# A change to a kernel

A Trainium2 kernel in Tile. Each change is traced through the code before it is run; then its result is given, and at the end why.

## The inputs

From the reference program:

~~~python
D_MODEL = 1024
BATCH = 1
SEQ = 512
DEPTH = 1
CHUNK = 64
MAX_STREAM_CHUNKS = 64
POOL_WINDOWS = (2, 4, 8, 16)
POOL_GROUPS = len(POOL_WINDOWS)
D_POOL = D_MODEL // 2
POOL_GW = D_POOL // POOL_GROUPS
D_CONV = D_MODEL // 2
CONV_WIDTH = 31
N_HEADS = 8
QK_NOPE = 64
QK_ROPE = 32
V_HEAD = 64
Q_LORA = 384
KV_LORA = 256
ROPE_THETA = 10000.0
Q_BLOCK = 128
N_BRANCH = 3
OFF_CONV = D_POOL
OFF_Q = OFF_CONV + 2 * D_CONV
OFF_KV = OFF_Q + Q_LORA
OFF_KR = OFF_KV + KV_LORA
OFF_GATE = OFF_KR + QK_ROPE
D_IN = OFF_GATE + N_BRANCH * D_MODEL
IN_SPLITS = (OFF_CONV, OFF_Q, OFF_KV, OFF_KR, OFF_GATE)
N_EXPERTS = 16
N_GROUPS = 4
EXPERTS_PER_GROUP = N_EXPERTS // N_GROUPS
TOPK_GROUPS = 1
TOP_K = 2
D_EXPERT = 512
MOE_BLOCK = 128
D_PLE = 256
DEEPNORM_ALPHA = (2 * DEPTH) ** 0.25
DEEPNORM_BETA = (8 * DEPTH) ** -0.25
LN_EPS = 1e-5
RMS_EPS = 1e-6
kernel_name = 'hybrid_pool_conv_mla_moe_deepnorm'
~~~

The reference program's inputs, by name, type and shape:

~~~text
x: float32 [1, 512, 1024]
p: float32 [1, 1, 512, 256]
positions: int32 [1, 512]
ln_in_g: float32 [1024]
ln_in_b: float32 [1024]
w_in: float32 [1, 1024, 5280]
b_gate: float32 [1, 3, 1024]
pool_w: float32 [1, 4, 128, 128]
pool_scale: float32 [1, 512]
pool_proj: float32 [1, 512, 1024]
conv_dw: float32 [1, 31, 512]
conv_b: float32 [1, 512]
conv_ln_g: float32 [1, 512]
conv_ln_b: float32 [1, 512]
conv_proj: float32 [1, 512, 1024]
q_norm_g: float32 [1, 384]
w_uq: float32 [1, 384, 768]
kv_norm_g: float32 [1, 256]
w_ukv: float32 [1, 256, 1024]
mla_proj: float32 [1, 512, 1024]
w_out: float32 [1, 1024, 1024]
ln1_g: float32 [1, 1024]
ln1_b: float32 [1, 1024]
w_router: float32 [1024, 16]
router_bias: float32 [16]
exp_w_up: float32 [1, 16, 1024, 1024]
exp_w_down: float32 [1, 16, 512, 1024]
ple_proj: float32 [1, 256, 1024]
ple_gate: float32 [1, 1024, 1024]
ln2_g: float32 [1, 1024]
ln2_b: float32 [1, 1024]
~~~

## The kernel

This version passes the check below. Parts that the changes do not touch are left out, as marked.

~~~python
import itertools
import math
from collections import deque
from contextlib import ExitStack
import concourse.bass as bass
import concourse.tile as tile
from concourse import mybir
from concourse._compat import with_exitstack
from concourse.masks import make_identity
F32 = mybir.dt.float32
F32R = mybir.dt.float32r
BF = mybir.dt.bfloat16
I32 = mybir.dt.int32
AF = mybir.ActivationFunctionType
OP = mybir.AluOpType
# ... lines 16 to 18 left out
P = 128
T = 512
D = 1024
KD = D // P
NT = T // P
NH = 8
E = 16
F = 512
CW = 31
ALPHA = 2.0 ** 0.25
LN_EPS = 1e-5
RMS_EPS = 1e-6
OFF_CONV = 512
# ... lines 32 to 38 stand in the diff
NR = 8
NS = 7
NR2 = 6
NR3 = 3
# ... lines 43 to 53 stand in the diff
def trunk_kernel(ctx: ExitStack, tc: tile.TileContext, a, out, dbg=None):
    nc = tc.nc
    dbg = dbg or {}
    def pool(stack, name, side="left", **kw):
        return stack.enter_context(tc.tile_pool(name=name, bufs=1, side=side, reuse_waits="tile", **kw))
    const = pool(ctx, "const")
    small = pool(ctx, "small")
# ... lines 61 to 67 stand in the diff
    h_d = dram.tile([T, D], F32, name="h_d")
    h1_d = dram.tile([T, D], F32, name="h1_d")
    mg_d = dram.tile([D, T], F32, name="mg_d")
    th_d = dram.tile([D, T], F32, name="th_d")
    acc_d = dram.tile([T + P, D], F32, name="acc_d")
    def unit(name, shape, dt=F32R):
        return gen.tile([P] + list(shape), dt, name=name, tag="u", bufs=NU)
    def punit(name, shape, dt=F32R):
        return pers.tile([P] + list(shape), dt, name=name, tag="v", bufs=NV)
    def runit(name, shape, dt=F32R):
        return right.tile([P] + list(shape), dt, name=name, tag="r", bufs=NR)
    def wide(name, n=T, dt=F32):
        return gen.tile([P, n], dt, name=name, tag="s", bufs=NS)
    def keep2k(name, n=T, dt=F32):
        return gen.tile([P, n], dt, name=name, tag="zc", bufs=6)
    def tiny(name, n, bufs=3, dt=F32):
        return small.tile([P, n], dt, name=name, bufs=bufs)
    def acc(name):
        return psum.tile([P, 512], F32, name=name, tag="acc", bufs=4)
    def trp(name, dt=F32):
        return psum.tile([P, 512], dt, name=name, tag="tr", bufs=2)
# ... lines 89 to 94 left out
    def wsrc(v, off, ld, nk, ncol):
        return bass.AP(tensor=v.tensor, offset=v.offset + off, ap=[[ld, P], [P * ld, nk], [1, ncol]])
    last_dve = [None]
    def split(raw, hi, lo, scale=None):
        if scale is None:
            nc.scalar.activation(hi, raw, AF.Copy)
            last_dve[0] = nc.vector.tensor_tensor(out=lo, in0=raw, in1=hi.bitcast(F32), op=OP.subtract)
        else:
            nc.scalar.activation(hi, raw, AF.Copy, scale=scale)
            last_dve[0] = nc.vector.scalar_tensor_tensor(out=lo, in0=raw, scalar=scale, in1=hi.bitcast(F32),
                                           op0=OP.mult, op1=OP.subtract)
    def mm3(o, lhs, rhs, first, last):
        nc.tensor.matmul(o, lhs[0], rhs[0], start=first, stop=False)
        nc.tensor.matmul(o, lhs[0], rhs[1], start=False, stop=False)
        nc.tensor.matmul(o, lhs[1], rhs[0], start=False, stop=last)
    ALL = slice(None)
    def pair(hl, *idx):
        return hl[0][idx], hl[1][idx]
    chunks = []
    ready, hls = {}, {}
    def want(key, name, off, ld, nk, ncol, alloc=None, gains=None):
        chunks.append((key, name, off, ld, nk, ncol, alloc, gains))
    raws = {}
    pg_hl = None
    emitted = [0]
    def raw_tile(key, shape):
        return gen.tile([P] + shape, F32, name="raw", tag="raw", bufs=3)
    def next_hl(nk, ncol):
        return [ring.tile([P, nk, ncol], F32R, name=n, tag=n, bufs=3) for n in ("whi", "wlo")]
    def emit_raw(i=None, alloc=None):
        i = len(raws) if i is None else i
        key, name, off, ld, nk, ncol = chunks[i][:6]
        pad = E if key[:2] == ("pg", 0) else 0
        raw = (alloc or raw_tile)(i, [nk, pad + ncol])
        if pad:
            nc.sync.dma_start(raw[:, :, :E], wsrc(a["w_router"], key[2] * 4 * P * E, E, nk, E))
        nc.sync.dma_start(raw[:, :, pad:], wsrc(a[name], off, ld, nk, ncol))
        raws[i] = raw
    def emit_chunk():
        i = emitted[0]
        emitted[0] += 1
        key, alloc, gains = chunks[i][0], chunks[i][6], chunks[i][7]
# ... lines 137 to 139 left out
        nk, ncol = raw.shape[1:]
# ... lines 141 to 153 left out
        ready[key] = hls[i] = hl
    def take(key, ahead=2):
        i = next(i for i, c in enumerate(chunks) if c[0] == key)
        while emitted[0] < min(i + 1 + ahead, half_chunks):
            emit_chunk()
        while len(raws) < min(i + 4, half_chunks):
            emit_raw()
        return ready.pop(key)
    def junk(n):
        return gen.tile([P, D], BF, name="jk", tag="fa", bufs=1)[:, :n]
    def layer_stats(x, n):
        s1 = tiny("s1", 1)
        jk = junk(n)
        nc.scalar.activation(jk, x, AF.Copy, accum_out=s1)
        nm = tiny("nm", 1)
# ... lines 169 to 172 left out
        ve = tiny("ve", 1)
        nc.vector.tensor_scalar(ve, s2, 1.0 / n, LN_EPS, op0=OP.mult, op1=OP.add)
        rs = tiny("rs", 1)
# ... lines 176 to 182 left out
    def load_gb(g, b, alloc, queue=nc.sync):
        r = []
        for n, v in (("lng", g), ("lnb", b)):
            t = alloc(n, [D], F32)
            queue.dma_start(t, bcast(v, 0, D))
            r.append(t)
        return r
# ... lines 190 to 198 left out
    for ch in '0g1b':
        if ch in "01":
            load_x(int(ch))
        else:
            t = punit("ln" + ch, [D], F32)
            nc.sync.dma_start(t, bcast(a["ln_in_" + ch], 0, D))
            gb_in.append(t)
    zb = wide("zb", dt=BF)
    nc.gpsimd.memset(zb, 0.0)
    ident = const.tile([P, P], F32, name="ident")
    make_identity(nc, ident)
    def spin(n):
        if n:
            o = acc("spin")
            for i in range(n):
                nc.tensor.matmul(o, zb[:, :P], zb, start=True, stop=True)
    W = [int(w) for w in '21,1'.split(',')]
    spin(W[0])
    mhalf = const.tile([P, 8], F32, name="mhalf")
    nc.vector.memset(mhalf, -0.5)
    warm = small.tile([P, 1], F32, name="warm", bufs=1)
    nc.scalar.activation(warm, mhalf[:, :1], AF.Copy)
    for m in range(4):
        for i, key in enumerate(("ca", "cg")):
            alloc = (lambda nk, nc_: [runit(f"wc{s}", [nk, nc_]) for s in range(2)]) if 3 <= 2 * m + i < 6 else None
            want((key, m), "w_in", OFF_CONV + 512 * i + P * m, D_IN, KD, P, alloc=alloc)
    for q in range(4):
        want(("lq", q), "w_in", OFF_Q + 2 * q * P * D_IN, D_IN, 2, 384,
             alloc=lambda nk, nc_: [punit(f"wlq{s}", [nk, nc_]) for s in range(2)])
    for q in range(3):
        want(("lk", q), "w_in", OFF_Q + 384 + 3 * q * P * D_IN, D_IN, min(3, KD - 3 * q), 288,
             alloc=lambda nk, nc_: [runit(f"wlk{s}", [nk, nc_]) for s in range(2)])
    def want_qkv(hf):
        want(("uq", hf, 0), "w_uq", 384 * hf, 768, 2, 384, gains=[("q_norm_g", 0), ("q_norm_g", 1)])
        want(("uq", hf, 1), "w_uq", 384 * hf + 2 * P * 768, 768, 1, 384, gains=[("q_norm_g", 2)])
# ... lines 234 to 237 left out
        want(("ukv", hf), "w_ukv", 512 * hf, D, 2, 512, gains=[("kv_norm_g", 0), ("kv_norm_g", 1)])
    EARLY = ['p2', 'q']
    def want_gate(br, m):
        want(("gl", br, m), "w_in", OFF_GATE + br * D + P * m, D_IN, KD, P)
# ... lines 242 to 250 left out
    def want_gates(br, proj):
        n = (len(EARLY), len(EARLY1), 0)[br]
        for m in range(KD):
            if m + n < KD:
                want_gate(br, m + n)
            if proj and m % 2 == 0:
                want(("pj", br, m // 2), proj, P * m, D, 4, 256)
    for m in range(4):
        want(("pu", m), "w_in", P * m, D_IN, KD, P)
        want_early(f"p{m}")
    want_qkv(0)
    want_early("k")
    want(("pw",), "pool_w", 0, P, 4, P)
    want_early("w")
    want_gates(0, "pool_proj")
    want_qkv(1)
    want_early1("k")
    want_gates(1, None)
    want_gates(2, "mla_proj")
    for m in range(0, KD, 2):
        want(("pj", 1, m // 2), "conv_proj", P * m, D, 4, 256)
    half_chunks = len(chunks)
# ... lines 273 to 282 stand in the diff
        for q in range(nk):
            want((part, e, n, q), {"xu": "exp_w_up", "xd": "exp_w_down"}[part],
                 e * 2 * nk * P * D + 2 * q * P * D + 512 * n, D, 2, 512)
    def want_down(e):
        for n in range(2):
            want_expert("xd", e, n)
    want_ple(0)
    want_ple(1)
    for n in range(2):
        want_expert("xu", 0, n)
# ... lines 293 to 304 stand in the diff
        else:
            load_x(int(ch))
    def new_T(name, alloc):
        return [[alloc(f"{name}{s}{q}", [2, T]) for q in range(KD // 2)] for s in range(2)]
    def kT_of(hl, k, cols):
        return hl[0][k // 2][:, k % 2, cols], hl[1][k // 2][:, k % 2, cols]
    def transpose_split(src, tt, hl, banks):
        for q in range(4):
            pp = banks[q]("tp")
            for k in range(2):
                nc.tensor.transpose(pp[:, sl(k)], src[:, sl(2 * q + k)], ident)
            split(pp[:, :256].rearrange("p (k c) -> p k c", k=2), hl[0][q][:, :, sl(tt)], hl[1][q][:, :, sl(tt)])
    def w_in_tile(o, w, cols=ALL):
        for k in range(KD):
            mm3(o[:, cols], pair(w, ALL, k, ALL), kT_of(hT, k, cols), k == 0, k == KD - 1)
    first = {}
    def spare(name):
        return psum.tile([P, 512], F32, name=name, tag="sc", bufs=2)
    PM = 1
    def start(n):
        for _ in range(n):
            i = len(first)
            key = chunks[i][0]
            ps = acc("c0") if i < 4 else spare("c0")
            w = take(key, 0)
# ... lines 330 to 333 left out
            for i, (u, v) in enumerate(((0, 0), (0, 1), (1, 0))):
                for k in range(KD):
                    nc.tensor.matmul(ps[:, :256], w[u][:, k, :], kT_of(hT, k, sl(0, 256))[v],
                                     start=i + k == 0, stop=i + k == KD + 1)
# ... lines 338 to 340 left out
    banks = {0: (trp, trp, spare, spare), 1: (acc, acc, trp, trp), 2: (trp, trp, spare, spare), 3: (trp,) * 4}
    for w in 's0 a00 s1 a10 a11 a01 h0 h1 T0 S1 T1 s2 c0 a20 c1 a21 s3 h2 a30 a31 T2 h3 T3 c2'.split():
        tt = int(w[1])
        if w[0] == "s":
            st[tt] = layer_stats(xt[tt], D)
# ... lines 346 to 349 left out
        elif w[0] == "T":
# ... lines 351 to 357 left out
    zs = [keep2k(f"z{m}", CW - 1 + T) for m in range(4)]
# ... lines 359 to 387 left out
    def vcol(name, i, half=False):
# ... lines 389 to 423 left out
    for m in range(4):
        pa = conv_tile(("ca", m))
        pg = conv_tile(("cg", m))
        th = wide("th")
        nc.scalar.activation(th, pg, AF.Tanh, scale=0.5)
# ... lines 429 to 431 left out
    def conv_norm():
        nrm = []
        for tt in range(NT):
# ... lines 435 to 437 left out
            nm, rs = layer_stats(pp, T)
# ... lines 439 to 444 left out
        for m in range(4):
# ... lines 446 to 448 left out
            th = wide("th")
# ... lines 450 to 469 left out
    for tt in range(NT):
# ... lines 471 to 507 left out
    nc.gpsimd.iota(rcnt, pattern=[[1, 16]], base=1, channel_multiplier=0,
                   allow_small_or_imprecise_dtypes=True)
# ... lines 510 to 542 left out
    for tt in range(NT):
# ... lines 544 to 547 left out
    def gate(br, m):
        ps = acc("gl")
        w_in_tile(ps, take(("gl", br, m)))
        th = wide("th")
        nc.scalar.activation(th, ps, AF.Tanh, scale=0.5, bias=vcol("b_gate", br * KD + m, True))
# ... lines 553 to 604 left out
        for tt in range(NT):
# ... lines 606 to 646 left out
        for tt in range(NT):
# ... lines 648 to 662 left out
    def attend(t, h, qp):
# ... lines 664 to 669 left out
            fas[h // 2] = gen.tile([P, T], F32, name="fa", tag="fa", bufs=1)
        fa = fas[h // 2]
        nk = 2 * qp + 2
# ... lines 673 to 675 left out
        for qb in (2 * qp, 2 * qp + 1):
            n = P * (qb + 1)
            nn = max(n, 256)
            ps = psum.tile([P, 512], F32, name="sc", tag="sc", bufs=2)
# ... lines 680 to 687 left out
            rs = tiny("rsm", 1)
# ... lines 689 to 697 left out
        po = psum.tile([P, 512], F32, name="po", tag="sc", bufs=2)
# ... lines 699 to 704 left out
        nc.vector.tensor_tensor(out=fa[pb:pb + 64, sl(qp, 256)], in0=po[0:64, :256], in1=tm[pb:pb + 64], op=OP.add)
        if j == 1 and qp == 1:
            i = h // 2
            if i % 2 == 0:
                att[i // 2] = [runit(f"att{s}", [2, T]) for s in range(2)]
            split(fa, att[i // 2][0][:, i % 2, :], att[i // 2][1][:, i % 2, :])
    mT = []
    wp = {}
    def project(br, m, src, th, part):
        if m % 2 == 0:
            wp[br] = take(("pj", br, m // 2))
        py = acc("y")
        for k in range(4):
            mm3(py, pair(wp[br], ALL, k, sl(m % 2)), (src(0, k), src(1, k)), k == 0, k == 3)
        nc.vector.scalar_tensor_tensor(out=th, in0=th, scalar=1.0, in1=py, op0=OP.add, op1=OP.mult)
        if part:
            pt_ = wide("part")
            nc.gpsimd.dma_start(pt_, mg_d[sl(m), :])
            nc.vector.tensor_tensor(out=th, in0=th, in1=pt_, op=OP.add)
# ... lines 724 to 729 left out
    pw = take(("pw",), 0)
# ... lines 731 to 733 left out
    for m in range(KD):
        attend(t0, m // 2, m % 2)
        if m + len(EARLY) < KD:
            ths[m + len(EARLY)] = gate(0, m + len(EARLY))
        th = ths[m]
        project(0, m, lambda s, k: pm[s][k // 2][:, k % 2, :], th, False)
        nc.gpsimd.dma_start(mg_d[sl(m), :], th)
# ... lines 741 to 743 left out
    for m in range(KD):
        attend(t1, 4 + m // 2, m % 2)
        if m + len(EARLY1) < KD:
            gate1(m + len(EARLY1))
        tap(TN[3][m])
    for m in range(KD):
        th = gate(2, m)
        project(2, m, lambda s, k: att[k // 2][s][:, k % 2, :], th, True)
        nc.gpsimd.dma_start(mg_d[sl(m), :], th)
# ... lines 753 to 760 left out
    mT = new_T("mT", runit)
    for m in range(KD):
        th = wide("thc")
        nc.gpsimd.dma_start(th, th_d[sl(m), :])
        project(1, m, lambda s, k: cvh[s][k // 2][:, k % 2, :], th, True)
        hi, lo = kT_of(mT, m, ALL)
        nc.scalar.activation(hi, th, AF.Copy, scale=0.5)
        nc.vector.scalar_tensor_tensor(out=lo, in0=th, scalar=0.5, in1=hi.bitcast(F32),
                                       op0=OP.mult, op1=OP.subtract)
    mix.close()
    manual = ExitStack()
# ... lines 772 to 780 stand in the diff
        return moe.tile([P, D], BF, name="jk", tag="s", bufs=4)[:, :n]
    def rt(n, *s, dt=F32):
        return moe.tile([P] + list(s), dt, name=n, bufs=1)
    raw_slots = deque([[pers, "v", NV, -1] for _ in range(NV)] + [[moe, "mr2", NR2, -1] for _ in range(NR2)])
    hl_slots = deque([(ring, ("whi", "wlo"), 3)] * 3 + [(moe, ("xhi", "xlo"), NP2)] * NP2)
    held = {"gb": True, "pg": True}
    late_raws = {next(i for i, c in enumerate(chunks) if c[0] == ("xu", 0, 0, q)): t
                 for q, t in enumerate(("xe0", "xe1", "ae", "yb"))}
    def raw_free():
        i = raw_slots[0][3]
        return not held[i] if i in held else i < emitted[0]
    def raw_tile(owner, shape, dt=F32):
        slot = raw_slots[0]
        raw_slots.rotate(-1)
        slot[3] = owner
        return slot[0].tile([P] + shape, dt, name="raw", tag=slot[1], bufs=slot[2])
    def next_hl(nk, ncol):
        pl, tags, n = hl_slots[0]
        hl_slots.rotate(-1)
        return [pl.tile([P, nk, ncol], F32R, name=t, tag=t, bufs=n) for t in tags]
    def prefetch():
        while raw_free():
# ... lines 803 to 808 stand in the diff
        advance(min(i + 1 + ahead, len(chunks)) - emitted[0])
        return ready.pop(key)
    def advance(n):
        for _ in range(n):
            emit_chunk()
            prefetch()
    def gather(si, xg):
        nc.gpsimd.indirect_dma_start(out=xg, out_offset=None, in_=h1_d[:, :],
                                     in_offset=bass.IndirectOffsetOnAxis(ap=si, axis=0),
                                     bounds_check=T - 1, oob_is_err=False)
        return xg
    first = emitted[0]
    while len(raws) < first + GB_AT:
        emit_raw()
    h1 = []
    for tt in range(NT):
        h1.append(resid.tile([P, D], F32, name=f"h1{tt}", bufs=1))
        nc.gpsimd.dma_start(h1[tt], h_d[sl(tt), :])
    gb1 = load_gb(a["ln1_g"], a["ln1_b"], lambda n, s_, dt: raw_tile("gb", s_))
    pg_hl = [raw_tile("pg", [4, PLO[1] + E], F32R) for _ in range(2)]
    pt = [wide(f"pt{j}").rearrange("p (t c) -> p t c", t=2) for j in range(2)]
# ... lines 830 to 832 left out
    rbias = rt("rbias", E)
    nc.sync.dma_start(rbias, bcast(a["router_bias"], 0, E))
    prefetch()
    h1T = [lunit(f"h1T{s_}", [KD, T]) for s_ in range(2)]
    pT = [lunit(f"pT{s_}", [2, T]) for s_ in range(2)]
    desc = rt("desc", E)
    nc.gpsimd.iota(desc, pattern=[[-1, E]], base=E, channel_multiplier=0, allow_small_or_imprecise_dtypes=True)
    tri = rt("tri", P, dt=BF)
    nc.gpsimd.memset(tri, 1.0)
    nc.gpsimd.affine_select(out=tri, in_=tri, compare_op=OP.is_gt, fill=0.0, base=0, pattern=[[1, P]],
                            channel_multiplier=-1)
    ones = rt("ones", P, dt=BF)
    nc.gpsimd.memset(ones, 1.0)
    tokid = rt("tokid", NT)
    nc.gpsimd.iota(tokid, pattern=[[P, NT]], base=-T, channel_multiplier=1, allow_small_or_imprecise_dtypes=True)
    slotf = rt("slotf", P)
    nc.gpsimd.iota(slotf, pattern=[[1, P]], base=0, channel_multiplier=0, allow_small_or_imprecise_dtypes=True)
    trash = rt("trash", 1)
    nc.gpsimd.iota(trash, pattern=[[0, 1]], base=0, channel_multiplier=1, allow_small_or_imprecise_dtypes=True)
    ps = {}
    def w_out_tiles(n, q, tt, w):
        for k in range(2):
            mm3(ps[n, tt], kT_of(mT, 2 * q + k, sl(tt)), pair(w, ALL, k, ALL), q == 0 and k == 0, q == 3 and k == 1)
    s1 = rt("s1h", NT, 2)
    def w_out_done(n, tt):
        hr = h1[tt][:, sl(n, 512)]
        nc.vector.scalar_tensor_tensor(out=hr, in0=hr, scalar=ALPHA, in1=ps[n, tt], op0=OP.mult, op1=OP.add,
                                       accum_out=s1[:, tt, n:n + 1])
    for tt in range(NT):
        ps[0, tt] = acc("wo")
    for q in range(4):
        w = take(("wo", 0, q), LA)
        for tt in range(NT):
            w_out_tiles(0, q, tt, w)
        if q == 1:
            for k in range(2):
                pp = trp("pp")
                for tt in range(NT):
                    nc.tensor.transpose(pp[:, sl(tt)], pt[tt // 2][:, tt % 2, sl(k)], ident)
                nc.scalar.activation(pT[0][:, k, :], pp, AF.Copy, scale=0.5)
                nc.vector.scalar_tensor_tensor(out=pT[1][:, k, :], in0=pp, scalar=0.5, in1=pT[0][:, k, :].bitcast(F32),
                                               op0=OP.mult, op1=OP.subtract)
    for tt in range(NT):
        w_out_done(0, tt)
    w2 = [take(("wo", 1, q), 4 - q) for q in range(4)]
    aff = rt("aff", NT, E)
    def norm_sums(tt):
        w_out_done(1, tt)
        nm = tiny("nm", 1)
        nc.vector.tensor_scalar(nm, s1[:, tt, 0:1], s1[:, tt, 1:2], -1.0 / D, op0=OP.add, op1=OP.mult)
        return nm
    def norm_scale(tt, nm):
        s2 = tiny("s2", 1)
        nc.scalar.activation(junk(D), h1[tt], AF.Square, bias=nm, accum_out=s2)
        nc.vector.scalar_tensor_tensor(out=h1[tt], in0=h1[tt], scalar=nm, in1=gb1[0], op0=OP.add, op1=OP.mult)
        ve = tiny("ve", 1)
        nc.vector.tensor_scalar(ve, s2, 1.0 / D, LN_EPS, op0=OP.mult, op1=OP.add)
        rs = tiny("rs", 1)
        nc.gpsimd.tensor_tensor(out=rs, in0=ve, in1=mhalf[:, :1], op=OP.pow)
        return rs
    def norm_shift(tt, rs):
        nc.vector.scalar_tensor_tensor(out=h1[tt], in0=h1[tt], scalar=rs, in1=gb1[1], op0=OP.mult, op1=OP.add)
        nc.gpsimd.dma_start(h1_d[sl(tt), :], h1[tt])
        dump("h1", tt, h1[tt])
    def h1_T(tt, bank=trp):
        for q in range(2):
            pp = bank("tp")
            for k in range(4):
                nc.tensor.transpose(pp[:, sl(k)], h1[tt][:, sl(4 * q + k)], ident)
            split(pp.rearrange("p (k c) -> p k c", k=4), h1T[0][:, sl(q, 4), sl(tt)], h1T[1][:, sl(q, 4), sl(tt)])
    pw_ = {}
    pgs = {}
    def ple_gate(q, tt, k0=0, k1=KD):
        n = PLO[q + 1] - PLO[q] + (E if q == 0 else 0)
# ... lines 907 to 915 stand in the diff
        if q == 0:
            nc.scalar.activation(aff[:, tt, :], pg[:, :E], AF.Tanh, scale=0.5)
            pg = pg[:, E:]
        nc.scalar.activation(th, pg, AF.Tanh, scale=0.5)
    def ple_proj(q, tt, pe):
        if ("pp", q) not in pw_:
            pw_["pp", q] = take(("pp", q))
        for k in range(2):
            mm3(pe, (pT[0][:, k, sl(tt)], pT[1][:, k, sl(tt)]), pair(pw_["pp", q], ALL, k, ALL), k == 0, k == 1)
    def ple_mm(q, tt, k0=0):
        ple_gate(q, tt, k0)
        n = PLO[q + 1] - PLO[q]
        th = moe.tile([P, n], F32, name="eth", bufs=3)
        ple_act(q, tt, th)
        pe = acc("pe") if q == 1 and tt < 2 else psum.tile([P, 512], F32, name="pe", tag="sc", bufs=2)
        ple_proj(q, tt, pe[:, :n])
        return q, tt, th, pe[:, :n]
    def ple_mul(th, pe):
        nc.vector.scalar_tensor_tensor(out=th, in0=th, scalar=1.0, in1=pe, op0=OP.add, op1=OP.mult)
    def ple_sum(q, tt, th):
        hr = h1[tt][:, PLO[q]:PLO[q + 1]]
        nc.vector.scalar_tensor_tensor(out=hr, in0=hr, scalar=ALPHA, in1=th, op0=OP.mult, op1=OP.add)
    def ple_add(q, tt, th, pe):
        ple_mul(th, pe)
        ple_sum(q, tt, th)
    def w_out_row(tt, qs):
        for q in qs:
            if q == 0:
                ps[1, tt] = psum.tile([P, 512], F32, name="wo", tag="sc", bufs=2)
# ... lines 945 to 955 left out
    advance(1)
    h1_T(1)
    rs = norm_scale(2, sums)
    w_out_row(3, range(1, 4))
    sums = norm_sums(3)
    norm_shift(2, rs)
    rs = norm_scale(3, sums)
    mrg.close()
    moer = pool(ctx, "moer", side="right")
    raw_slots.extendleft([[moer, "mr3", NR3, -1] for _ in range(NR3)])
    for i, t in late_raws.items():
        emit_raw(i, lambda i, shape: moer.tile([P] + shape, F32, name="raw", tag=t, bufs=1))
    advance(1)
    norm_shift(3, rs)
    held["gb"] = False
    prefetch()
    th0 = [wide("th0").rearrange("p (t c) -> p t c", t=2)[:, :, :PLO[1]] for _ in range(2)]
    ple_gate(0, 0)
    ple_act(0, 0, th0[0][:, 0])
    h1_T(2, acc)
    ple_gate(0, 1, 0, 4)
    h1_T(3)
    ple_gate(0, 1, 4)
    ple_act(0, 1, th0[0][:, 1])
    advance(2)
    ple_gate(0, 2)
# ... lines 982 to 1025 left out
    selm2 = rt("selm2", NT, E)
    nc.vector.scalar_tensor_tensor(out=selm2, in0=oh[0], scalar=-2e30, in1=selm, op0=OP.mult, op1=OP.add)
    first_max(selm2, E, "oh1", oh[1])
    ohb = rt("ohb", NT, E, dt=BF)
    nc.vector.tensor_tensor(out=ohb, in0=oh[0], in1=oh[1], op=OP.add)
    f0 = ple_mm(1, 0)
    ple_gate(1, 1)
    pps = trp("pos")
    for tt in range(NT):
# ... lines 1035 to 1037 left out
    wts = rt("wts", NT, 2)
    wsum = rt("wsum", NT)
    pk_ = rt("pk", NT, 2)
    prod = [rt(f"prod{c}", NT, E) for c in range(2)]
# ... lines 1042 to 1057 left out
    for c in range(2):
        nc.vector.tensor_tensor(out=rv[c][:, :, 1, :], in0=oh[c], in1=wts[:, :, c:c + 1].to_broadcast([P, NT, E]),
                                op=OP.mult)
        av = wide("av").rearrange("p (t s) -> p t s", t=NT)
        nc.vector.tensor_tensor(out=av, in0=slotf[:, None, :].to_broadcast([P, NT, P]),
                                in1=pk_[:, :, c:c + 1].to_broadcast([P, NT, P]), op=OP.is_equal)
        avs.append(av)
    for j in range(2):
        ple_mul(th0[j], pe0[j])
    f1 = ple_mm(1, 1, KD)
    ple_gate(1, 2, 0, 4)
    pslot = trp("slot")
    for c in range(2):
        for tt in range(NT):
            nc.tensor.matmul(pslot[:, :48], avs[c][:, tt, :], rv[c][:, tt].rearrange("p a e -> p (a e)"),
                             start=(c == 0 and tt == 0), stop=(c == 1 and tt == NT - 1))
    gidx = rt("gidx", E, dt=I32)
    nc.vector.tensor_scalar(gidx, pslot[:, :E], float(T), None, op0=OP.add)
    xg = moer.tile([P, D], F32, name="xg", tag="xg", bufs=1)
    nc.gpsimd.memset(xg, 0.0)
    gather(gidx[:, 0:1], xg)
    ple_add(*f0)
    f2 = ple_mm(1, 2, 4)
    ple_add(*f1)
    advance(1)
    for tt in range(NT):
        ple_sum(0, tt, th0[tt // 2][:, tt % 2])
    sv = rt("sv", 3, E)
    nc.vector.tensor_copy(sv.rearrange("p a e -> p (a e)"), pslot[:, :48])
    sif = rt("sif", E)
    nc.vector.tensor_scalar(sif, sv[:, 2, :], -1.0, 1.0, op0=OP.mult, op1=OP.add)
    nc.vector.scalar_tensor_tensor(out=sif, in0=sif, scalar=trash, in1=sv[:, 0, :], op0=OP.mult, op1=OP.add)
    sidx = rt("sidx", E, dt=I32)
    nc.vector.tensor_scalar(sidx, sif, float(T), None, op0=OP.add)
    ple_add(*f2)
    ple_gate(1, 3, 0, 4)
    advance(1)
    def flip(xg, q):
        pp = trp("tx")
        for k in range(4):
            nc.tensor.transpose(pp[:, sl(k)], xg[:, sl(4 * q + k)], ident)
        split(pp.rearrange("p (k c) -> p k c", k=4), xe[0][:, sl(q, 4), :], xe[1][:, sl(q, 4), :])
    def up_proj(xe, w_up, up, count):
        for _ in range(count):
            k, n, w = next(w_up)
            mm3(up[n], pair(xe, ALL, k, ALL), w, k == 0, k == KD - 1)
    def glu(up):
        s = wide("s")
# ... lines 1106 to 1116 stand in the diff
    def down_proj(ae, w_dn):
        dn = [psum.tile([P, 512], F32, name="dn", tag="sc", bufs=2) for _ in range(2)]
# ... lines 1119 to 1133 stand in the diff
        for q in range(first, last):
            w = take(key + (n, q), ahead)
            for k in range(2):
                yield 2 * q + k, n, pair(w, ALL, k, ALL)
    def row_stream(v, base, nk):
        for k in range(nk):
            raw = raw_tile(None, [2, 512])
            ix = small.tile([P, 1], I32, name="ix", bufs=4)
            nc.vector.tensor_scalar(ix, base, float(k * P), None, op0=OP.add)
            nc.gpsimd.indirect_dma_start(out=raw.rearrange("p n c -> p (n c)"), out_offset=None,
                                         in_=v.rearrange("l e k n -> (l e k) n"),
                                         in_offset=bass.IndirectOffsetOnAxis(ap=ix, axis=0))
            hl = next_hl(2, 512)
            split(raw, hl[0], hl[1])
            for n in range(2):
                yield k, n, pair(hl, ALL, n, ALL)
    def extra_block(i, cum, cume, eid, lane):
        def st(n, *s, dt=F32):
            return moe.tile([P] + list(s), dt, name=n, tag="x" + n, bufs=1)
# ... lines 1153 to 1165 left out
        pslot = trp("slot")
        for c in range(2):
            for tt in range(NT):
                hit = st("hit", E)
                nc.vector.tensor_tensor(out=hit, in0=oh[c][:, tt, :], in1=es, op=OP.mult)
                rv = st("rvx", 3)
                nc.vector.tensor_reduce(out=rv[:, 2:3], in_=hit, axis=AX.X, op=OP.add)
# ... lines 1173 to 1175 left out
                nc.vector.tensor_tensor(out=sp, in0=pk_[:, tt, c:c + 1], in1=shift, op=OP.subtract)
                av = wide("av")[:, :P]
                nc.vector.tensor_scalar(av, slotf, sp, None, op0=OP.is_equal)
                nc.tensor.matmul(pslot[:, :3], av, rv, start=(c == 0 and tt == 0), stop=(c == 1 and tt == NT - 1))
        sx = st("sx", 3)
        nc.vector.tensor_copy(sx, pslot[:, :3])
        sf = st("sf", 1)
        nc.vector.tensor_scalar(sf, sx[:, 2:3], -1.0, 1.0, op0=OP.mult, op1=OP.add)
        nc.vector.scalar_tensor_tensor(out=sf, in0=sf, scalar=trash, in1=sx[:, 0:1], op0=OP.mult, op1=OP.add)
        si = st("si", 1, dt=I32)
        nc.vector.tensor_scalar(si, sf, float(T), None, op0=OP.add)
        bu = st("bu", 1)
        nc.vector.tensor_scalar(bu, er[:, 0:1], float(D), lane, op0=OP.mult, op1=OP.add)
        bd = st("bd", 1)
        nc.vector.tensor_scalar(bd, er[:, 0:1], float(F), lane, op0=OP.mult, op1=OP.add)
        up = [acc("up") for _ in range(2)]
        xg = raw_tile(None, [D])
        nc.gpsimd.memset(xg, 0.0)
        gather(si, xg)
        for q in range(2):
            flip(xg, q)
        up_proj(xe, row_stream(a["exp_w_up"], bu, KD), up, 2 * KD)
        scatter(down_proj(act_T(glu(up)), row_stream(a["exp_w_down"], bd, 4)), sx[:, 1:2], si)
    def overflow(n_extra):
        with tc.If(n_extra > 0, label="extra"):
            eid = rt("eid", E)
            nc.gpsimd.iota(eid, pattern=[[1, E]], base=0, channel_multiplier=0, allow_small_or_imprecise_dtypes=True)
            lane = rt("lane", 1)
            nc.gpsimd.iota(lane, pattern=[[0, 1]], base=0, channel_multiplier=1, allow_small_or_imprecise_dtypes=True)
            cume = rt("cume", E)
            nc.vector.tensor_copy(cume[:, 0:1], over[:, 0:1])
            for j in range(1, E):
                nc.vector.tensor_tensor(out=cume[:, j:j + 1], in0=cume[:, j - 1:j], in1=over[:, j:j + 1], op=OP.add)
            cum = rt("cum", E)
            nc.vector.tensor_tensor(out=cum, in0=cume, in1=over, op=OP.subtract)
            for i in range(7):
                extra_block(i, cum, cume, eid, lane)
    def final_loads():
        for tt in range(NT):
            nc.gpsimd.dma_start(h1[tt], acc_d[sl(tt), :], accum_op=OP.add)
    def up_part(e, n):
        if n == 0:
            ups[e] = [acc("up") for _ in range(2)]
        for q in range(2):
            up_proj(xe, stream(("xu", e), n, 2 * q, 2 * q + 2, LA if e < E - 1 else 2), ups[e], 4)
            if n == 1 and e == 0:
                flip(xg, q)
    def down_tiles():
        return [psum.tile([P, 512], F32, name="dn", tag="sc", bufs=2) for _ in range(2)]
# ... lines 1225 to 1276 stand in the diff
        flip(xg, q)
    gather(gidx[:, 1:2], xg)
    ple_add(*ple_mm(1, 3, 4))
    up_part(0, 0)
    pcn = trp("cnt")
    for tt in range(NT):
        nc.tensor.matmul(pcn[:, :E], ones, ohb[:, tt, :], start=tt == 0, stop=tt == NT - 1)
    over = rt("over", E)
    nc.vector.tensor_scalar(over, pcn[:, :E], 128.0, None, op0=OP.is_gt)
    for j in (2, 3):
        nc.vector.scalar_tensor_tensor(out=over, in0=pcn[:, :E], scalar=128.0 * j, in1=over, op0=OP.is_gt, op1=OP.add)
    nov = rt("nov", 2)
    nc.vector.tensor_reduce(out=nov[:, 0:1], in_=over, axis=AX.X, op=OP.add)
    nc.vector.tensor_scalar(nov[:, 1:2], nov[:, 0:1], 1.0, None, op0=OP.min)
    novi = rt("novi", 2, dt=I32)
    nc.vector.tensor_copy(novi, nov)
    up_part(0, 1)
    for e in range(E):
        s = glu(ups[e])
        if 0 < e < E - 1:
            for q in range(2):
                flip(xg, q)
        if e + 2 < E:
            gather(gidx[:, e + 2:e + 3], xg)
        if 0 < e < E - 1:
# ... lines 1302 to 1312 stand in the diff
            up_part(e + 1, 0)
# ... lines 1314 to 1380 stand in the diff
        'mla_proj', 'w_out', 'ln1_g', 'ln1_b', 'w_router', 'router_bias', 'exp_w_up', 'exp_w_down', 'ple_proj',
        'ple_gate', 'ln2_g', 'ln2_b']
def kernel(**inputs):
    import numpy as np
    import concourse.bacc as bacc
    from concourse.bass_utils import run_bass_kernel_spmd
    nc = bacc.Bacc("TRN2", target_bir_lowering=False, num_devices=1)
    arrays, aps = {}, {}
    for name in _INS:
        v = np.ascontiguousarray(inputs[name])
        arrays[f"in_{name}_dram"] = v
        aps[name] = nc.dram_tensor(f"in_{name}_dram", v.shape, mybir.dt.from_np(v.dtype), kind="ExternalInput").ap()
    out = nc.dram_tensor("out_0_dram", (1, T, D), F32, kind="ExternalOutput").ap()
# ... lines 1394 to 1397 left out
~~~

## The check

Each version is built for the chip and then run in the instruction-level simulator with its race detector on. The run must end, and the outputs must be finite and agree with the reference within bounds. A version can fail by a data race, a semaphore race, a deadlock, NaN or inf, wrong values, a read of memory that it has not written, or a refusal by the build. The simulator fills memory that was never written with NaN and refuses most reads of bytes that still belong to an earlier tile. Tile gives a tile its slot at its first write; tiles of one tag take their slots in the order in which the code first writes them, while other ready work may be reordered; a deadlock over slots is found when the kernel is built.

## Change 1, to the kernel above

~~~diff
--- before.py
+++ after.py
@@ -32,7 +32,8 @@
 OFF_Q = 1536
 OFF_GATE = 2208
 D_IN = 5280
-PLO = (0, 240, 502, 764, 1024)
+PLO = (0, 240, 512)
+HALF = 512
 NEG = -1e30
 NU = 13
 NV = 10
@@ -43,11 +44,9 @@
 NP2 = 1
 LA = 3
 TAP_LAG = 3
-AT = [int(c) for c in '3210222']
 GB_AT = 11
-PLE_AT = (4, 9)
-FINAL = ('f00 f10 f01 f11 f20 f21 f30 f31 b00 b01 a0 b10 b11 a1 s00 s01 p00 p01 b20 b21 a2 s10 s11 p10 t11 '
-         'b30 b31 a3 s20 s21 p20 t21 s30 p30 s31 t31')
+COUNT_AT = 9
+FINAL = ('dp', 'dp', 'dp', 'dd')
 def sl(i, n=P):
     return slice(i * n, (i + 1) * n)
 @with_exitstack
@@ -61,7 +60,7 @@
     ring = pool(ctx, "ring")
     psum = pool(ctx, "psum", space=PSUM)
     dram = pool(ctx, "dram", space=DRAM)
-    mix, mrg, late = ExitStack(), ExitStack(), ExitStack()
+    mix, mrg = ExitStack(), ExitStack()
     pers = pool(ctx, "pers")
     gen = pool(mix, "gen")
     right = pool(mrg, "right", side="right")
@@ -273,10 +272,12 @@
     for n in range(2):
         for q in range(4):
             want(("wo", n, q), "w_out", 2 * q * P * D + 512 * n, D, 2, 512)
+    PLK = (4, 3)
     def want_ple(q):
         n = PLO[q + 1] - PLO[q]
-        for j in range(2):
-            want(("pg", q, j), "ple_gate", PLO[q] + 4 * j * P * D, D, 4, n)
+        nk = PLK[q]
+        for j in range((KD + nk - 1) // nk):
+            want(("pg", q, j), "ple_gate", PLO[q] + nk * j * P * D, D, min(nk, KD - nk * j), n)
         want(("pp", q), "ple_proj", PLO[q], D, 2, n)
     def want_expert(part, e, n):
         nk = 4 if part == "xu" else 2
@@ -293,12 +294,16 @@
     for e in range(E):
         if e > 0:
             want_down(e - 1)
-        if e in PLE_AT:
-            want_ple(2 + PLE_AT.index(e))
         if e + 1 < E:
             for n in range(2):
                 want_expert("xu", e + 1, n)
     want_down(E - 1)
+    def late_tile(nk, ncol):
+        return [pers.tile([P, nk, ncol], F32R, name=n, tag="v", bufs=NV) for n in ("lhi", "llo")]
+    for q in range(4):
+        want(("lg", q), "ple_gate", HALF + 2 * q * P * D, D, 2, HALF, alloc=late_tile)
+    want(("lp",), "ple_proj", HALF, D, 2, HALF, alloc=late_tile)
+    N_LAST = 9
     for ch in 'w23':
         if ch == "w":
             emit_raw()
@@ -772,9 +777,8 @@
     manual.enter_context(tc.manual_schedule())
     resid = pool(ctx, "resid")
     moe = pool(ctx, "moe")
-    lateA = pool(late, "lateA")
     def lunit(name, shape, dt=F32R):
-        return lateA.tile([P] + list(shape), dt, name=name, bufs=1)
+        return moe.tile([P] + list(shape), dt, name=name, bufs=1)
     def wide(name, n=T, dt=F32):
         return moe.tile([P, n], dt, name=name, tag="s", bufs=4)
     def junk(n):
@@ -803,6 +807,11 @@
             i = next((i for i in range(emitted[0], len(chunks)) if i not in raws and i not in late_raws), None)
             if i is None:
                 return
+            if i == len(chunks) - N_LAST:
+                for slot in [s_ for s_ in raw_slots if s_[0] is pers]:
+                    raw_slots.remove(slot)
+                if not raw_free():
+                    return
             emit_raw(i)
     def take(key, ahead=0):
         i = next(i for i, c in enumerate(chunks) if c[0] == key)
@@ -907,9 +916,10 @@
         if k0 == 0:
             pgs[q, tt] = acc("plg")[:, :n]
         for k in range(k0, k1):
-            if ("pg", q, k // 4) not in pw_:
-                pw_["pg", q, k // 4] = take(("pg", q, k // 4))
-            mm3(pgs[q, tt], (h1T[0][:, k, sl(tt)], h1T[1][:, k, sl(tt)]), pair(pw_["pg", q, k // 4], ALL, k % 4, ALL),
+            j, i = divmod(k, PLK[q])
+            if ("pg", q, j) not in pw_:
+                pw_["pg", q, j] = take(("pg", q, j))
+            mm3(pgs[q, tt], (h1T[0][:, k, sl(tt)], h1T[1][:, k, sl(tt)]), pair(pw_["pg", q, j], ALL, i, ALL),
                 k == 0, k == KD - 1)
     def ple_act(q, tt, th):
         pg = pgs[q, tt]
@@ -1106,11 +1116,11 @@
         nc.scalar.activation(s, up[0], AF.Silu)
         nc.vector.tensor_tensor(out=s, in0=s, in1=up[1], op=OP.mult)
         return s
-    def act_T(s, pl=None):
+    def act_T(s, tag="ae"):
         pp = trp("ta")
         for k in range(4):
             nc.tensor.transpose(pp[:, sl(k)], s[:, sl(k)], ident)
-        ae = (pl or moer).tile([P, 2, 4, P], F32R, name="ae", tag="ae", bufs=1)
+        ae = moer.tile([P, 2, 4, P], F32R, name="ae", tag=tag, bufs=1)
         ae = [ae[:, s_] for s_ in range(2)]
         split(pp.rearrange("p (k c) -> p k c", k=4), ae[0], ae[1])
         return ae
@@ -1119,15 +1129,10 @@
         for k, n, w in w_dn:
             mm3(dn[n], pair(ae, ALL, k, ALL), w, k == 0, k == 3)
         return dn
-    def scatter(dn, wt, si, later=None):
-        yb = moer.tile([P, D], F32, name="yb", tag="yb", bufs=1)
+    def scatter(dn, wt, si, tag="yb"):
+        yb = moer.tile([P, D], F32, name="yb", tag=tag, bufs=1)
         for n in range(2):
             nc.scalar.activation(yb[:, sl(n, 512)], dn[n], AF.Copy, scale=wt)
-        if later is not None:
-            later.append((yb, si))
-            return
-        scatter_dma(yb, si)
-    def scatter_dma(yb, si):
         nc.gpsimd.indirect_dma_start(out=acc_d[:, :], out_offset=bass.IndirectOffsetOnAxis(ap=si, axis=0),
                                      in_=yb, in_offset=None, compute_op=OP.add)
     def stream(key, n, first, last, ahead=None):
@@ -1225,52 +1230,22 @@
     def down_part(dn, ae, e, n, q, ahead):
         for k, n, w in stream(("xd", e), n, q, q + 1, ahead):
             mm3(dn[n], pair(ae, ALL, k, ALL), w, k == 0, k == 3)
-    def down(ae, e):
+    def down(ae, e, tag="yb"):
         dn = down_tiles()
         for n in range(2):
             for q in range(2):
                 down_part(dn, ae, e, n, q, LA)
-        scatter(dn, sv[:, 1, e:e + 1], sidx[:, e:e + 1], later if e == E - 3 else None)
-    def weighted(dn, e, n):
-        i = e - E + 2
-        split(dn[n], yl[i][0][:, n, :], yl[i][1][:, n, :], sv[:, 1, e:e + 1])
-    later, gb2 = [], []
-    HOLD = 4
-    SCJ = 0
-    def last_scatter(j):
-        if j == SCJ:
-            if HOLD:
-                hold = tiny("hold", 1, 1)
-                nc.gpsimd.tensor_copy(hold, hls[emitted[0] - HOLD][0][:, 0, :1].bitcast(F32))
-            scatter_dma(*later.pop())
-            assert len(raws) == len(chunks)
-            gb2.extend(load_gb(a["ln2_g"], a["ln2_b"], punit))
-            for slot in [s_ for s_ in raw_slots if s_[0] is pers]:
-                raw_slots.remove(slot)
+        scatter(dn, sv[:, 1, e:e + 1], sidx[:, e:e + 1], tag)
     def last_downs(ae, s):
-        last_scatter(0)
-        e = E - 2
-        dn = down_tiles()
-        down_part(dn, ae, e, 0, 0, AT[0])
-        last_scatter(1)
-        down_part(dn, ae, e, 0, 1, AT[1])
-        last_scatter(2)
-        ae2 = act_T(s, lateB)
-        down_part(dn, ae, e, 1, 0, AT[2])
-        last_scatter(3)
-        down_part(dn, ae, e, 1, 1, AT[3])
-        last_scatter(4)
-        weighted(dn, e, 0)
-        advance(AT[4])
-        weighted(dn, e, 1)
-        advance(AT[5])
-        last_scatter(5)
-        e = E - 1
         dn = down_tiles()
         for n in range(2):
             for q in range(2):
-                down_part(dn, ae2, e, n, q, AT[6])
-            weighted(dn, e, n)
+                down_part(dn, ae, E - 2, n, q, LA)
+            if n == 0:
+                ae2 = act_T(s, "xg")
+        scatter(dn, sv[:, 1, E - 2:E - 1], sidx[:, E - 2:E - 1])
+        down(ae2, E - 1, "xe0")
+        advance(len(chunks) - emitted[0])
     ups = {}
     xe = [moer.tile([P, KD, P], F32R, name=f"xe{s_}", tag=f"xe{s_}", bufs=1) for s_ in range(2)]
     for q in range(2):
@@ -1302,11 +1277,6 @@
             down(ae, e - 1)
         elif e == E - 1:
             last_downs(ae, s)
-        if e in PLE_AT:
-            for tt in range(NT):
-                ple_add(*ple_mm(2 + PLE_AT.index(e), tt))
-                if tt == 0:
-                    advance(1)
         if 0 < e < E - 1:
             ae = act_T(s)
         if e + 1 < E:
@@ -1314,67 +1284,56 @@
             if e == 0:
                 ae = act_T(s)
             up_part(e + 1, 1)
-        if e == PLE_AT[1]:
+        if 0 < e <= NT:
+            nc.gpsimd.tensor_scalar(h1[e - 1][:, HALF:], h1[e - 1][:, HALF:], ALPHA, None, op0=OP.mult)
+        if e == COUNT_AT:
             n_extra = nc.values_load(novi[0:1, 0:1], min_val=0, max_val=7)
             any_extra = nc.values_load(novi[0:1, 1:2], min_val=0, max_val=1)
             tc.mark_branch_hint_location("extra", any_extra, engines=mybir.ALL_ENGINES)
-            late.close()
-            lateB = pool(ctx, "lateB")
-            toks = wide("toks")
-            nc.gpsimd.iota(toks, pattern=[[1, T]], base=-T, channel_multiplier=0,
-                           allow_small_or_imprecise_dtypes=True)
-            hits = [lateB.tile([P, T], F32R, name=f"hit{i}", bufs=1) for i in range(2)]
-            for i in range(2):
-                nc.vector.tensor_scalar(hits[i], toks, sv[:, 0, E - 2 + i:E - 1 + i], None, op0=OP.is_equal)
-            yl = [[lateB.tile([P, 2, 512], F32R, name=f"yl{i}{s_}", bufs=1) for s_ in range(2)] for i in range(2)]
     manual.close()
     overflow(n_extra)
     manual.enter_context(tc.manual_schedule())
+    gb2 = load_gb(a["ln2_g"], a["ln2_b"], lambda n, s_, dt: raw_tile("gb2", s_))
     final_loads()
-    bank = iter("aaaattss")
-    po, ag, nm, rs, ft = {}, {}, {}, {}, {}
-    def final_psum(tt, n):
-        po[tt, n] = dict(a=acc, t=trp, s=spare)[next(bank)]("fin")
-    def combine(tt, n, i):
-        for s_ in range(2):
-            nc.tensor.matmul(po[tt, n], hits[i][:, sl(tt)], yl[i][s_][:, n, :], start=i + s_ == 0, stop=False)
-    def residual(tt, n):
-        nc.tensor.matmul(po[tt, n], ident, h1[tt][:, sl(n, 512)], start=False, stop=True)
-    def fin(tt, n):
-        final_psum(tt, n)
-        combine(tt, n, 0)
-        combine(tt, n, 1)
-        residual(tt, n)
-    bst = [rt(f"fb{tt}", 2, 6) for tt in range(NT)]
-    def stat(tt, n):
-        nc.vector.bn_stats(out=bst[tt][:, n, :], in_=po[tt, n])
-    def aggr(tt):
-        ag[tt] = rt(f"fa{tt}", 2)
-        nc.vector.bn_aggr(out=ag[tt], in_=bst[tt].rearrange("p n c -> p (n c)"))
+    lg = [ready.pop(("lg", q)) for q in range(4)]
+    lp = ready.pop(("lp",))
+    def late_embedding(tt):
+        pe = psum.tile([P, 512], F32, name="pe", tag="sc", bufs=2)
+        for k in range(2):
+            mm3(pe, (pT[0][:, k, sl(tt)], pT[1][:, k, sl(tt)]), pair(lp, ALL, k, ALL), k == 0, k == 1)
+        pg = acc("plg")
+        for k in range(KD):
+            mm3(pg, (h1T[0][:, k, sl(tt)], h1T[1][:, k, sl(tt)]), pair(lg[k // 2], ALL, k % 2, ALL),
+                k == 0, k == KD - 1)
+        th = wide("th")
+        nc.scalar.activation(th, pg, AF.Tanh, scale=0.5)
+        ple_mul(th, pe)
+        return th
+    def final_norm(tt, th):
+        x = [h1[tt][:, sl(n, HALF)] for n in range(2)]
+        bst = tiny("bst", 12).rearrange("p (n c) -> p n c", n=2)
+        nc.vector.bn_stats(out=bst[:, 0, :], in_=x[0])
+        nc.vector.tensor_tensor(out=x[1], in0=x[1], in1=th, op=OP.add)
+        nc.vector.bn_stats(out=bst[:, 1, :], in_=x[1])
+        ag = tiny("ag", 2)
+        nc.vector.bn_aggr(out=ag, in_=bst.rearrange("p n c -> p (n c)"))
         ve = tiny("ve", 1)
-        nc.vector.tensor_scalar(ve, ag[tt][:, 1:2], LN_EPS, None, op0=OP.add)
-        rs[tt] = rt(f"frs{tt}", 1)
-        nc.gpsimd.tensor_tensor(out=rs[tt], in0=ve, in1=mhalf[:, :1], op=OP.pow)
-    def half(tt, n):
-        if tt not in ft:
-            ft[tt] = moer.tile([P, D], F32, name="ft", tag=("xe0", "xe1", "xg", "ae")[tt], bufs=1)
-        return ft[tt][:, sl(n, 512)]
-    def scaled(tt, n):
-        nc.vector.scalar_tensor_tensor(out=half(tt, n), in0=po[tt, n], scalar=ag[tt][:, 0:1],
-                                       in1=gb2[0][:, sl(n, 512)], op0=OP.subtract, op1=OP.mult)
-    def shifted(tt, n):
-        hr = half(tt, n)
-        nc.vector.scalar_tensor_tensor(out=hr, in0=hr, scalar=rs[tt], in1=gb2[1][:, sl(n, 512)],
-                                       op0=OP.mult, op1=OP.add)
-        nc.sync.dma_start(out[sl(tt), sl(n, 512)], hr)
-    def shifted_p(tt, n):
-        hr = half(tt, n)
-        nc.scalar.activation(hr, hr, AF.Copy, scale=rs[tt])
-        nc.gpsimd.tensor_tensor(out=hr, in0=hr, in1=gb2[1][:, sl(n, 512)], op=OP.add)
-        nc.sync.dma_start(out[sl(tt), sl(n, 512)], hr)
-    FN = dict(f=fin, b=stat, a=aggr, s=scaled, t=shifted, p=shifted_p)
-    for w in FINAL.split():
-        FN[w[0]](*map(int, w[1:]))
+        nc.vector.tensor_scalar(ve, ag[:, 1:2], LN_EPS, None, op0=OP.add)
+        rs = tiny("rs", 1)
+        nc.gpsimd.tensor_tensor(out=rs, in0=ve, in1=mhalf[:, :1], op=OP.pow)
+        for n in (1, 0):
+            nc.vector.scalar_tensor_tensor(out=x[n], in0=x[n], scalar=ag[:, 0:1], in1=gb2[0][:, sl(n, HALF)],
+                                           op0=OP.subtract, op1=OP.mult)
+        for n in (1, 0):
+            if FINAL[tt][n] == "p":
+                nc.scalar.activation(x[n], x[n], AF.Copy, scale=rs)
+                nc.gpsimd.tensor_tensor(out=x[n], in0=x[n], in1=gb2[1][:, sl(n, HALF)], op=OP.add)
+            else:
+                nc.vector.scalar_tensor_tensor(out=x[n], in0=x[n], scalar=rs, in1=gb2[1][:, sl(n, HALF)],
+                                               op0=OP.mult, op1=OP.add)
+            nc.sync.dma_start(out[sl(tt), sl(n, HALF)], x[n])
+    for tt in range(NT):
+        final_norm(tt, late_embedding(tt))
     manual.close()
 _INS = ['x', 'p', 'positions', 'ln_in_g', 'ln_in_b', 'w_in', 'b_gate', 'pool_w', 'pool_scale', 'pool_proj',
         'conv_dw', 'conv_b', 'conv_ln_g', 'conv_ln_b', 'conv_proj', 'q_norm_g', 'w_uq', 'kv_norm_g', 'w_ukv',
~~~

### Trace

1. Hunks in order.
 - PLO becomes (0, 240, 512). AT, PLE_AT and SCJ go. FINAL becomes four two-letter words. The `late` stack goes.
 - `want_ple` uses PLK = (4, 3), so group 1 now has gate chunks of 3, 3 and 2 rows of k.
 - Five chunks are appended, ("lg", 0..3) and ("lp",), with hi/lo tiles in `pers` tag "v".
 - h1T and pT move into `moe`.
 - `prefetch` drops the pers raw slots at `len(chunks) - N_LAST`.
 - `ple_gate` indexes with divmod.
 - `act_T` and `scatter` take a tag. `last_downs` uses "xg" and "xe0" in `moer`.
 - The deferred scatter, `hits` and `yl` go.
 - h1's upper half is scaled by ALPHA on GpSimd for e = 1..4.
 - The tail is rewritten: gb2, late embedding, bn_stats, two output halves.

2. Chunk shapes. Group 0 has 240 columns plus 16 padding, with nk = 4, which matches the hard-coded `key[2] * 4 * P * E` in `emit_raw`. Group 1 is 3 x 272 = 816 elements, below the 1024 of the other ring tiles. Offsets: `nk * j * P * D` gives k = 0, 3, 6, and the last nk is min(3, 8 - 6) = 2. In `ple_gate`, k = 7 gives j = 2, i = 1, which is inside 2 rows. The split call `ple_gate(1, 3, 0, 4)` then `ple_mm(1, 3, 4)` covers k 0..3 and 4..7 once each.

3. Ring slots. `hl_slots` has 3 + NP2 = 4 entries. Group 1 used three chunks (two gate, one proj) and now uses four. `f0 = ple_mm(1, 0)` takes the proj chunk, so pg10, pg11, pg12 and pp1 are all emitted. If no other advance is hidden, the `advance(1)` after `ple_add(*f1)` emits ("xu",0,0,0), four later, into pg10's slot. Question: is pg10 finished? No: `ple_gate(1, 3, 0, 4)` comes afterwards and reads k = 0..2 from it.
 Taken engine by engine, those matmuls need only h1T, pg10 and an acc bank. acc goes to pgs10, pe, pgs11, pe, pgs12, pgs13, and the sixth needs any free bank, such as that of pgs11, last read by the Tanh in `f1`. So TensorE could run on and free the slot. If slots are granted strictly in code order under `manual_schedule`, this is a stuck slot. `raw_free` in the code hints at such an order, but the rule is not printed, so this stays a possible deadlock.

4. Late tiles. lg is 4 x 2 tiles and lp is 2, together 10 = NV, each 2 x 512 x 4 = 4096 bytes. N_LAST = 9 is four xd chunks of expert 15 plus five late chunks. At that index the pers raws are removed, leaving 6 + 3 = 9 raw slots. Earlier raws in pers belong to chunks emitted before ("lg", 0), so their readers come first. If `raw_free` is false, the function returns and the next call meets the same i with nothing left to remove. The count closes.

5. gb2. `raw_tile("gb2")` is called after all chunks are emitted by `advance(len(chunks) - emitted[0])`. Its slots come from the nine remaining ones, and `raw_free` is not called again, so the absent `held` key does no harm.

6. Tail arithmetic. h1 columns 0..511 receive ALPHA and the embedding through `ple_sum` for q = 0, 1. Columns 512.. are scaled on GpSimd for e - 1 = 0..3, once per tt. Then `final_loads` adds acc_d, and `th` is added in `final_norm`. `ple_mul` gives (tanh + 1) * pe, and pT carries the 0.5. h1T was made earlier, so the gate reads unscaled h1. The values agree with a layout in which only the residual is scaled. GpSimd touches SBUF only. po banks and identity matmuls go away with their waits.

7. Tag "xg" for ae2. `act_T(s, "xg")` allocates [P, 2, 4, P] F32R = 4096 bytes, the size of xg. The outer xg's last gather is at e = 13 (e + 2 < 16), and its last flip is at e = 14. In `extra_block`, xg is a local `raw_tile(None, [D])`. The old xg has no later access, so this slot frees.

8. Tag "xe0" for the last yb. `down(ae2, E - 1, "xe0")` calls `scatter`, which does `yb = moer.tile([P, D], F32, name="yb", tag=tag, bufs=1)`. Tag "xe0" has one slot, held by xe[0], created once before the expert loop by `xe = [moer.tile(... tag=f"xe{s_}", bufs=1) ...]`. Question: does xe[0] have an access after this scatter? `last_downs` runs at e = 15. After the loop come `manual.close()` and `overflow(n_extra)`. That traces `tc.If(n_extra > 0)` with seven `extra_block` calls whatever the runtime count. Each one runs `flip(xg, q)`, whose body is `split(..., xe[0][:, sl(q, 4), :], xe[1][...])`, then `up_proj(xe, ...)`.
 `flip` is a closure over the outer xe, and no printed line gives the outer xe a new tile. A rebinding inside the hidden part of `extra_block` would not change what `flip` writes.

9. Consequence. A slot is released only after all accessors of its tile, and xe[0]'s last accessors are inside the If. The yb write by `nc.scalar.activation(yb...)` needs that only slot before the If. The extra blocks cannot precede it: the If is one scheduled unit after it, and its first `scatter` adds into the same acc_d as the yb scatter, so it is ordered behind that. yb waits for xe[0]'s release and the release waits for the If behind yb. The removed code used tag "xe0" for `ft` only after `overflow`, which is why it had no such cycle.

10. Other uses. In the extra blocks, `act_T` with "ae" and `scatter` with "yb" make fresh tiles. The late raw for "xe0" was consumed before xe was first written. These close.

11. Weighing. Step 8 holds on every schedule, because the tile accessed in the If keeps its one slot. Step 3 is met earlier, but only under strict code-order slots, and would be the same class. A data race is unlikely, since Tile orders all these accesses. The forecast is that the build finds a slot deadlock, with yb in "xe0" waiting on xe[0].

Verdict before the run: it deadlocks (chance of passing: 8 in 100).

### Result

The version deadlocked.

~~~text
DeadlockException: Deadlock detected!
Tile yb_8112 (needed by I-8113, InstActivation from kernel.py::1135) is waiting for a slot of tag 'xe0' of pool 'moer' (bufs=1); all of that tag's slots are held by xe0_5165.
If the tiles on a line above must be live at the same time, raise bufs= for their tag or give some of them another tag.
  line 1353, in kernel: with tile.TileContext(nc) as tc:
~~~

## Trying a fix

Steps 8 and 9 found this: yb_8112 is the last expert's yb, and xe0_5165 is xe[0], still used by the extra blocks. The yb needs another slot of D floats; "ae" fits, as expert E - 2's ae is last read in `last_downs` beforehand.

~~~diff
--- before.py
+++ after.py
@@ -1245,5 +1245,5 @@
                 ae2 = act_T(s, "xg")
         scatter(dn, sv[:, 1, E - 2:E - 1], sidx[:, E - 2:E - 1])
-        down(ae2, E - 1, "xe0")
+        down(ae2, E - 1, "ae")
         advance(len(chunks) - emitted[0])
     ups = {}
~~~

The slot of "ae" is released by matmuls that precede this yb, and the extra blocks take it only after the scatter, so no cycle remains. Both tiles are 4096 bytes per partition, so space is unchanged. The residual risk is a second fault in the late chunks or the rewritten tail, which never ran; the ring question of step 3 did not surface in the message. Chance of passing: 82 in 100.

The patched version passed the check.

The pass confirms that giving the last `yb` the tag "ae" removes the cycle, and the late chunks and tail also pass the check, though the patched version was not run on a chip. The patch cures the fault and gives up no part of the change: the reads of `ae` by expert E - 2's matmuls already come before the `dn` that this `yb` copies. `ae2` in "xg" is sound, as the outer `xg` is last read at e = 14 and each extra block makes its own `xg`.

## Why change 1 failed

The deciding rule is that a tile keeps its slot until its last accessor. It comes from how Tile releases slots, and no hardware rule is involved. A closure called inside the `tc.If` counts as such an accessor, whatever the runtime count of extra blocks. Before the change, tag "xe0" was used again only for `ft`, first written after `overflow`.

On a chip. The build stops while the instructions are being ordered, so no program exists and nothing reaches a chip.

The trace in hindsight. The forecast was right, by the right cause; steps 8 and 9 decided it. The recount holds: 10 late tiles, 9 raw slots left, `hl_slots` of 4, last `xg` gather at e = 13.

Step 3's possible deadlock on the ring slot of the first group-1 gate chunk rested on a guess about strict slot order and on left-out lines. The patched version keeps those lines and passes, so that doubt closes.

To carry over. When a change gives a new tile the single-slot tag of an older one, list every access of the older tile, including those through closures and inside a conditional block traced later, and check that the last one can run before the new tile's first write.
